# A change to a kernel

A Trainium2 kernel in Tile. Each change is traced through the code before it is run; then its result is given, and at the end why.

## The inputs

From the reference program:

~~~python
D_MODEL = 1024
BATCH = 1
SEQ = 512
DEPTH = 1
ATTN_HEADS = 8
ATTN_KV_HEADS = 2
ATTN_GROUP = ATTN_HEADS // ATTN_KV_HEADS
HEAD_DIM = 64
WINDOW = 128
BLOCK = 128
NUM_BUCKETS = 32
MAX_DISTANCE = 128
GLA_HEADS = 4
GLA_KEY_DIM = D_MODEL // 2
GLA_VAL_DIM = D_MODEL
GLA_HEAD_K = GLA_KEY_DIM // GLA_HEADS
GLA_HEAD_V = GLA_VAL_DIM // GLA_HEADS
GLA_GATE_RANK = 16
GLA_GATE_TAU = 16.0
GLA_CHUNK = 64
D_FF = -(-8 * D_MODEL // (3 * 256)) * 256
PLE_DIM = 256
EPS = 1e-6
SPLITS = (ATTN_HEADS * HEAD_DIM, ATTN_KV_HEADS * HEAD_DIM, ATTN_KV_HEADS * HEAD_DIM,
          GLA_KEY_DIM, GLA_KEY_DIM, GLA_VAL_DIM, GLA_GATE_RANK, GLA_VAL_DIM,
          D_MODEL, D_MODEL)
D_IN = (ATTN_HEADS * HEAD_DIM + 2 * ATTN_KV_HEADS * HEAD_DIM + 2 * GLA_KEY_DIM
        + 2 * GLA_VAL_DIM + GLA_GATE_RANK + 2 * D_MODEL)
kernel_name = "hybrid_swa_gla_gated_merge"
_first_inputs = setup_inputs
_narrow_inputs = setup_inputs
~~~

The reference program's inputs, by name, type and shape:

~~~text
x: float32 [1, 512, 1024]
p: float32 [1, 1, 512, 256]
w_in: float32 [1, 1024, 5904]
w_gk2: float32 [1, 16, 512]
b_gk: float32 [1, 512]
sinks: float32 [1, 8]
rel_table: float32 [32, 8]
w_proj_attn: float32 [1, 512, 1024]
w_proj_gla: float32 [1, 1024, 1024]
gla_norm: float32 [1, 256]
w_out: float32 [1, 1024, 1024]
norm_mix: float32 [1, 1024]
norm_ffn: float32 [1, 1024]
w_ffn_in: float32 [1, 1024, 5632]
w_ffn_out: float32 [1, 2816, 1024]
norm_ple: float32 [1, 1024]
w_ple_gate: float32 [1, 1024, 1024]
w_ple: float32 [1, 256, 1024]
norm_final: float32 [1024]
~~~

## The kernel

This version passes the check below. Parts that the changes do not touch are left out, as marked.

~~~python
from contextlib import ExitStack, nullcontext
from itertools import chain
import concourse.bass as bass
import concourse.tile as tile
from concourse import mybir
from concourse.masks import make_identity
from concourse._compat import with_exitstack
F32 = mybir.dt.float32
F32R = mybir.dt.float32r
U8 = mybir.dt.uint8
AF = mybir.ActivationFunctionType
ALU = mybir.AluOpType
AX = mybir.AxisListType
P = 128
S = 512
D = 1024
NT = S // P
KD = D // P
EPS = 1e-6
SMALL = (16, 8, 4, 2, 1)
NB = 384
NEG = -1e30
C_QA, C_KA, C_VA = 0, 512, 640
C_QG, C_KG, C_VG = 768, 1280, 1792
C_GK, C_OG, C_GA, C_GG = 2816, 2832, 3856, 4880
D_FF = 2816
# ... lines 27 to 53 left out
):
# ... lines 55 to 62 left out
    cpool = ctx.enter_context(tc.tile_pool(name="cpool", bufs=1))
    big = ctx.enter_context(tc.tile_pool(name="big", bufs=16))
    wp = ctx.enter_context(tc.tile_pool(name="wp", bufs=4))
    tp = ctx.enter_context(tc.tile_pool(name="tp", bufs=8))
    sm = ctx.enter_context(tc.tile_pool(name="sm", bufs=4))
    psum = ctx.enter_context(tc.tile_pool(name="psum", bufs=8, space=bass.MemoryType.PSUM))
    dram = ctx.enter_context(tc.tile_pool(name="dram", bufs=1, space=bass.MemoryType.DRAM))
    ALL = slice(None)
    def tok(t):
        return slice(t * P, (t + 1) * P)
    def a8(name, shape=(P, 4, S), dt=F32):
        return big.tile(list(shape), dt, tag="a8", name=name)
    def t2(name, shape=(P, 512), dt=F32):
        return tp.tile(list(shape), dt, tag="t2", name=name)
    def bank(name):
        return psum.tile([P, 512], F32, tag="ps", name=name)
    class Split:
        def __init__(self, name, n=KD):
            self.hi = [a8(f"{name}_h{i}", dt=F32R) for i in range(-(-n // 4))]
            self.lo = [a8(f"{name}_l{i}", dt=F32R) for i in range(-(-n // 4))]
        def part(self, i, *at):
            return self.hi[i][(ALL,) + at], self.lo[i][(ALL,) + at]
        def rows(self, k):
            return self.part(k // 4, k % 4, ALL)
        def tile(self, k, t):
            return self.part(k // 4, k % 4, tok(t))
    def split(dst, src, scale=None, eng=nc.vector):
        hi, lo = dst
        if scale is None:
            ins = nc.scalar.copy(hi, src)
            eng.tensor_tensor(out=lo, in0=src, in1=hi.bitcast(F32), op=ALU.subtract)
        else:
            ins = nc.scalar.activation(hi, src, AF.Copy, scale=scale)
            nc.vector.scalar_tensor_tensor(
                out=lo, in0=src, scalar=scale, in1=hi.bitcast(F32), op0=ALU.mult, op1=ALU.subtract
            )
        return ins.ins
    def mm3(ps, l, r, first, last, more=False):
        kw = dict(skip_group_check=True) if more else {}
        nc.tensor.matmul(ps, lhsT=l[0], rhs=r[0], start=first, stop=False, **kw)
        nc.tensor.matmul(ps, lhsT=l[0], rhs=r[1], start=False, stop=False, **kw)
        nc.tensor.matmul(ps, lhsT=l[1], rhs=r[0], start=False, stop=last, **kw)
    wk = w_in.rearrange("(k p) c -> p k c", p=P)
    wpa = w_proj_attn.rearrange("(g t d) c -> g d t c", g=2, d=64)
# ... lines 107 to 113 left out
    def u_quad(name, mat, c0):
        units.append((name, None, [[((ALL,), mat[:, 4 * kh : 4 * kh + 4, c0 : c0 + 256])] for kh in range(2)]))
    def u_rows(name, mat, k0, n, c0, ncol=512, per=2):
        for u in range(n // per):
            k = k0 + per * u
            units.append((f"{name}{u}", (per, ncol), [((ALL,), mat[:, k : k + per, c0 : c0 + ncol])]))
    for u in range(4):
        ks = slice(2 * u, 2 * u + 2)
        units.append(
            (
                f"v0{u}",
# ... lines 125 to 131 left out
    u_rows("v2", wk, 0, KD, C_VG + 512, 256, 4)
    units.append(("ka", (KD, 128), [((ALL,), wk[:, :, C_KA : C_KA + 128])]))
    u_rows("v1", wk, 0, KD, C_VG)
    for i in range(2):
        for kh in range(2):
            pieces = []
            for g in range(2):
                c0 = C_QA + (4 * g + 2 * i) * 64
                pieces.append(((ALL, ALL, slice(128 * g, 128 * g + 128)), wk[:, 4 * kh : 4 * kh + 4, c0 : c0 + 128]))
            units.append((f"qa{i}{kh}", (4, 256), pieces))
    for i in range(4):
        u_quad(f"qk{i}", wk, C_QG + 256 * i)
    for i in range(4):
        u_quad(f"og{i}", wk, C_OG + 256 * i)
    for i in range(4):
        u_rows(f"ga{i}", wk, 0, KD, C_GA + 256 * i, 256, 4)
        units.append(
            (
                f"pa{i}",
# ... lines 151 to 157 left out
        u_rows(f"pg{i}", wpg, 0, KD, 256 * i, 256, 4)
    for i in range(2):
        u_rows(f"wo{i}", wo, 0, KD, 512 * i)
    for i in range(2):
        u_rows(f"pl{i}", wpl, 0, 2, 512 * i)
    FFN = ((0, 8), (8, 8), (16, 6))
    for gi, (f0, nf) in enumerate(FFN):
        for i in range(nf // 2):
            u_quad(f"fg{gi}{i}", wfi, (f0 + 2 * i) * P)
            u_quad(f"fu{gi}{i}", wfi, D_FF + (f0 + 2 * i) * P)
        for i in range(2):
            u_rows(f"fo{gi}{i}", wfo, f0, nf, 512 * i)
    GATE = ((0, 512, 2), (512, 256, 4), (768, 256, 4))
    for i, (c0, ncol, per) in enumerate(GATE):
        u_rows(f"gt{i}", wpgt, 0, KD, c0, ncol, per)
    class Weights:
        RAW, WS, SUMS, AHEAD = 4, 2, 5, 2
        POOL = ("qk",)
        def __init__(self):
            self.raw, self.whole, self.sums, self.ready = [], [], {}, []
            self.pos = 0
            self.after = None
            self.loads, self.parts = [], []
            for name, shape, pieces in units:
                if shape is None:
                    self.loads += [None] * (len(self.loads) % 2)
                first = len(self.loads)
                if shape is None:
                    self.loads += [(f"{name}r{kh}", (4, 256), src) for kh, src in enumerate(pieces)]
                    self.parts += [(f"{name}.{j}", ("cols", j), first) for j in range(4)]
                else:
                    self.loads.append((f"{name}r", shape, pieces))
                    self.parts.append((name, ("all", 0), first))
        def load_to(self, i):
            while len(self.raw) <= min(i, len(self.loads) - 1):
                n = len(self.raw)
                if n % 2 == 0:
                    self.whole.append(wp.tile([P, 2, 1024], F32, tag="raw", name=f"raw{n // 2}", bufs=self.RAW // 2))
                if self.loads[n] is None:
                    self.raw.append(None)
                    continue
                name, (kt, ncol), pieces = self.loads[n]
                t = self.whole[-1][:, n % 2, 0 : kt * ncol].rearrange("p (k c) -> p k c", k=kt)
                for dst, src in pieces:
                    self.dma = nc.sync.dma_start(t[dst], src)
                self.raw.append(t)
        def sums_to(self, i):
            for name, (kind, j), r in self.parts[: i + 1]:
                if kind == "all" or j or r in self.sums:
                    continue
                def sub(out, a, b, op=ALU.subtract, eng=nc.gpsimd):
                    with tc.issue_after(self.after) if self.after else nullcontext():
                        eng.tensor_tensor(out=out, in0=a, in1=b, op=op)
                self.load_to(r + 1)
                s31, s24 = self.sums[r] = [wp.tile([P, 2, 4, P], F32, tag="ws", name=f"{name}s{i}", bufs=self.WS) for i in range(2)]
                w = self.whole[r // 2]
                at = lambda o, step: bass.AP(tensor=w.tensor, offset=w.offset + o, ap=[list(w.ap[0]), [step, 2], [256, 4], [1, P]])
                sub(s31, at(0, 1024 + P), at(P, 0), eng=nc.vector)
                sub(s24[:, 0], s31[:, 1], self.raw[r][:, :, 0:P], ALU.add)
                sub(s24[:, 1], self.raw[r + 1][:, :, 0:P], s24[:, 0])
        def split_to(self, i):
            while len(self.ready) <= min(i, len(self.parts) - 1):
                n = len(self.ready)
                name, (kind, j), r = self.parts[n]
                self.load_to(r + 1 if kind == "cols" else r)
                shape = {"all": self.loads[r][1], "cols": (1 if j == 3 else 2, 4, P)}[kind]
                w = tuple(wp.tile([P, *shape], F32R, tag=f"w{x}", name=f"{name}_{x}") for x in "hl")
                at = lambda *k: (w[0][(ALL,) + k], w[1][(ALL,) + k])
                if kind == "all" and name[:2] == "gt":
                    kt, ncol = shape
                    raw = self.raw[r]
                    for k in range(kt):
                        split(at(k), raw[:, k, :], scale=gple[:, int(name[3:]) * kt + k, :])
                elif name[:2] == "qa":
                    src = self.raw[r].rearrange("p k (g e d) -> p k e g d", g=2, e=2)
                    for i in range(2):
                        split(tuple(x[:, :, tok(i)].rearrange("p k (g d) -> p k g d", g=2) for x in w), src[:, :, i])
                elif kind == "all":
                    split(w, self.raw[r], eng=nc.gpsimd if name == "v01" else nc.vector)
                elif j == 0 and name[:2] not in self.POOL:
                    split(w, self.whole[r // 2].rearrange("p h (k c) -> p h k c", k=4)[:, :, :, 0:P])
                elif j == 0:
                    for kh in range(2):
                        split(at(kh), self.raw[r + kh][:, :, 0:P], eng=nc.gpsimd if kh else nc.vector)
                elif j == 3:
                    split(at(0), self.raw[r + 1][:, :, P:], eng=nc.gpsimd if name[:2] in self.POOL else nc.vector)
                else:
                    self.sums_to(n)
                    split(w, self.sums[r][2 - j])
                self.ready.append(w)
                self.load_to(r + self.RAW)
        def take(self, name, ahead=AHEAD):
            assert self.parts[self.pos][0] == name, (self.parts[self.pos][0], name)
            self.split_to(self.pos + ahead)
            if ahead:
                self.sums_to(self.pos + self.SUMS)
            self.pos += 1
            return self.ready[self.pos - 1]
    W = Weights()
    def aside(dst, src):
        with tc.issue_after(W.dma.ins):
            nc.sync.dma_start(dst, src)
    ident = cpool.tile([P, P], F32, name="ident")
    make_identity(nc, ident)
    mhalf = cpool.tile([P, 1], F32, name="mhalf")
    nc.gpsimd.memset(mhalf, -0.5)
    junk = cpool.tile([P, 512], mybir.dt.bfloat16, name="junk")
    def gain_tile(dst, g):
        nc.gpsimd.dma_start(dst, g.rearrange("(o d) -> o d", o=1).broadcast_to([P, D]))
        return [(dst, ALL)]
    def rsqrt(a, name):
        r = sm.tile([P, 1], F32, tag="rstd", name=name)
        return r, nc.gpsimd.tensor_tensor(out=r, in0=a, in1=mhalf, op=ALU.pow)
    def mean_eps(ss, n, name, eps=EPS):
        r = sm.tile([P, 1], F32, tag="ms", name=name)
        nc.vector.tensor_scalar(out=r, in0=ss, scalar1=1.0 / n, scalar2=eps, op0=ALU.mult, op1=ALU.add)
        return r
    def add_mean(ss, n, rest, name):
        r = sm.tile([P, 1], F32, tag="ms2", name=name)
        nc.vector.scalar_tensor_tensor(out=r, in0=ss, scalar=1.0 / n, in1=rest, op0=ALU.mult, op1=ALU.add)
        return r
    def norm_a(src, gain, xn, name):
        s2 = sm.tile([P, 2], F32, tag="s2", name=name)
        for i in range(2):
            nc.scalar.activation(junk, src[:, i * 512 : (i + 1) * 512], AF.Square, accum_out=s2[:, i : i + 1])
        m = add_mean(s2[:, 1:2], D, mean_eps(s2[:, 0:1], D, name + "m"), name + "n")
        r, ins = rsqrt(m, name + "r")
        for g, cs in gain:
            nc.vector.scalar_tensor_tensor(out=xn[:, cs], in0=src[:, cs], scalar=r, in1=g, op0=ALU.mult, op1=ALU.mult)
        return ins
    x0 = [a8(f"x0_{i}", (P, 2, D)) for i in range(2)]
    xn = a8("xn0", (P, 2, D))
    raw = [a8(f"hr{kh}") for kh in range(2)]
    g8 = t2("g8", (KD, P))
    first = nc.sync.dma_start(x0[0][:, 0, 0:512], x[tok(0), 0:512])
    nc.scalar.dma_start(x0[0][:, 0, 512:1024], x[tok(0), 512:1024])
    nc.scalar.dma_start(g8, norm_mix.rearrange("(k d) -> k d", d=P))
    for t in range(1, NT):
        with tc.issue_after(first.ins):
            W.load_to(min(2 * t - 1, 3))
        with tc.issue_after(W.dma.ins):
            first = nc.sync.dma_start(x0[t // 2][:, t % 2, :], x[tok(t), :])
    ones = t2("ones", (P, 512), mybir.dt.bfloat16)
    nc.vector.memset(ones, 1.0)
    idle = bank("idle")
    def warm(n):
        for _ in range(n):
            ins = nc.tensor.matmul(idle, lhsT=ones[:, 0:P], rhs=ones, start=True, stop=True)
        return ins.ins
    gmix = cpool.tile([P, KD, 1], F32, name="gmix")
    ps = bank("gT")
    with tc.issue_after(warm(5)):
        ins = nc.tensor.transpose(out=ps[:, 0:KD], in_=g8, identity=ident[0:KD, 0:KD])
    nc.vector.tensor_copy(gmix[:, :, 0], ps[:, 0:KD])
    with tc.issue_after(ins.ins):
        warm(6)
    class HQuads(Split):
        def sums(self):
            (r11, r12), (r21, r22) = ((r[:, :, 0:256], r[:, :, 256:512]) for r in raw)
            self.t = {}
            for x, o, a, b in (("t1", r11, r11, r12), ("t3", r12, r22, r12), ("t2", r22, r22, r11), ("t4", r21, r21, r22)):
                self.t[x] = a8(f"h_{x}", (P, 2, 4, 256), F32R)
                minus = x == "t3"
                nc.vector.tensor_tensor(out=o, in0=a, in1=b, op=ALU.add if minus else ALU.subtract)
                split((self.t[x][:, 0], self.t[x][:, 1]), o, scale=-1.0 if minus else None)
                yield
        def q(self, x):
            if x[0] == "t":
                return self.t[x][:, 0], self.t[x][:, 1]
            return self.part(int(x[1]) - 1, ALL, slice(256 * (int(x[2]) - 1), 256 * int(x[2])))
    hT = HQuads("h")
    kv = a8("kv", (P, 2, 512))
    k_aT = kv[:, 0, :]
    v_a = kv[:, 1, :].rearrange("p (t d) -> p t d", t=NT)
    v_g = [a8(f"v_g{i}", (P, NT, 512)) for i in range(2)]
    gple = cpool.tile([P, KD, 1], F32, name="gple")
    gk_low = cpool.tile([P, NT, 16], F32, name="gk_low")
    def n0a(t):
        src, dst, name = x0[t // 2][:, t % 2, :], xn[:, t % 2, :], f"n0_{t}"
        s2 = sm.tile([P, 2], F32, tag="s2", name=name)
        nc.scalar.activation(junk, src[:, 0:512], AF.Square, accum_out=s2[:, 0:1])
        if t:
            sq = nc.scalar.activation(junk, src[:, 512:1024], AF.Square, accum_out=s2[:, 1:2])
        else:
            sq = nc.vector.scalar_tensor_tensor(
                out=dst[:, 512:1024], in0=src[:, 512:1024], scalar=1.0, in1=src[:, 512:1024],
                op0=ALU.mult, op1=ALU.mult, accum_out=s2[:, 1:2],
            )
        m = add_mean(s2[:, 1:2], D, mean_eps(s2[:, 0:1], D, name + "m"), name + "n")
        r, _ = rsqrt(m, name + "r")
        nc.vector.tensor_scalar_mul(dst[:, 0:512], src[:, 0:512], r)
        return nc.scalar.activation(dst[:, 512:1024], src[:, 512:1024], AF.Copy, scale=r).ins
    def n0b(t):
        for half in range(2):
            ps = bank(f"n0_{t}t{half}")
            for j in range(4):
                nc.tensor.transpose(out=ps[:, tok(j)], in_=xn[:, t % 2, tok(half * 4 + j)], identity=ident)
            dst = raw[half][:, :, tok(t)]
            nc.vector.tensor_tensor(
                out=dst, in0=ps.rearrange("p (j t) -> p j t", j=4),
                in1=gmix[:, 4 * half : 4 * half + 4, :].broadcast_to([P, 4, P]), op=ALU.mult,
            )
            ins = split(hT.part(half, ALL, tok(t)), dst)
        return ins
    def tok_mms(ps, w, lhs, t, k0, nk, ncol, first, last):
        for k in range(nk):
            mm3(
                ps[:, :ncol],
                lhs.tile(k0 + k, t),
                (w[0][:, k, :], w[1][:, k, :]),
                first and k == 0,
                last and k == nk - 1,
            )
    def v0_evac(t, ps):
        nc.scalar.copy(v_a[:, t, :], ps[:, 0:128])
        nc.vector.tensor_copy(v_g[1][:, t, 256:512], ps[:, 128:384])
        return nc.vector.tensor_copy(gk_low[:, t, :], ps[:, 384:400]).ins
    with tc.issue_after(n0a(0)):
        W.split_to(0)
    with tc.issue_after(n0b(0)):
        n0a(1)
        W.split_to(1)
    us = []
    for t in range(NT):
        ps = bank(f"v0ps{t}")
        for u in range(4):
            if t == 0:
                us.append(W.take(f"v0{u}", 0))
            tok_mms(ps, us[u], hT, t, 2 * u, 2, 400, u == 0, u == 3)
            if u == 0 and t + 2 < NT:
                last = n0a(t + 2)
            if u == 3 and t + 1 < NT:
                n0b(t + 1)
            if t == NT - 1 and u >= 1:
                with tc.high_priority(offset=1000):
                    W.split_to(W.pos + u - 1)
        done = v0_evac(t, ps)
    bgk = cpool.tile([P, 4], F32, name="bgk")
    glag = cpool.tile([P, 2], F32, name="glag")
    sink = cpool.tile([P, 8], F32, name="sink")
    nsink = cpool.tile([P, 8], F32, name="nsink")
    rt = cpool.tile([32, 8], F32, name="rt")
# ... lines 400 to 413 left out
    nbgk = cpool.tile([P, 4], F32, name="nbgk")
    masks = cpool.tile([P, 6, 32], U8, name="masks")
    with tc.issue_after(done):
        nc.vector.tensor_copy(rts, rt.unsqueeze(1).broadcast_to([32, 16, 8]))
        nc.vector.tensor_scalar_mul(glag, glag, 0.5)
        nc.vector.tensor_scalar_mul(nsink, sink, -1.0)
        nc.vector.tensor_scalar_mul(nbgk, bgk, -1.0)
        nc.vector.tensor_copy(masks, mraw)
    def tok_inner(name, lhs, k0, nk, ncol, evac, per=2):
        nu = nk // per
        pss = [bank(f"{name}ps{t}") for t in range(NT)]
        for u in range(nu):
            w = W.take(f"{name}{u}")
            for t in range(NT):
                tok_mms(pss[t], w, lhs, t, k0 + per * u, per, ncol, u == 0, u == nu - 1)
                if u == nu - 1:
                    evac(t, pss[t])
                if t % 2:
                    yield
    def tok_outer(name, lhs, k0, nk, ncol, evac, per=2, order=(0, 1, 2, 3)):
        nu = nk // per
        ws = [W.take(f"{name}{u}", 0) for u in range(nu)]
        for t in order:
            ps = bank(f"{name}ps{t}")
            for u in range(nu):
                tok_mms(ps, ws[u], lhs, t, k0 + per * u, per, ncol, u == 0, u == nu - 1)
                if u == nu - 1:
                    evac(t, ps)
                if t == order[-1]:
                    W.split_to(W.pos + u)
                if u % 2:
                    yield
    def fm_mms(ps, w, cols, rhs, k0, nk, first, last):
        for k in range(nk):
            mm3(ps, (w[0][:, k, cols], w[1][:, k, cols]), rhs.rows(k0 + k), first and k == 0, last and k == nk - 1)
    def quad_pair(name, act, c, evac):
        pa, pb, pc = (bank(f"{name}p{x}") for x in "abc")
        H = (slice(0, 256), slice(256, 512))
        def product(ps, w, i, x, first=True):
            hi, lo = act.q(x)
            for k in range(4):
                mm3(ps, (w[0][:, i, k, :], w[1][:, i, k, :]), (hi[:, k, :], lo[:, k, :]), first and k == 0, k == 3, not first)
        def add(out, a, b):
            with tc.high_priority(offset=1000):
                nc.vector.tensor_tensor(out=out, in0=a, in1=b, op=ALU.add)
        def copy(out, a):
            with tc.high_priority(offset=1000):
                nc.scalar.copy(out, a)
        part = t2(f"{name}u"), t2(f"{name}v")
        p1, u2, u3, u4 = (part[i // 2][:, H[i % 2]] for i in range(4))
        run = pa[:, H[0]]
        w = W.take(f"{name}.0")
        product(run, w, 0, "b11")
        copy(p1, run)
        product(pb[:, H[0]], w, 1, "b21")
        add(c[0][:, H[0]], pb[:, H[0]], p1)
        yield
        w = W.take(f"{name}.1")
        product(run, w, 0, "t2", False)
        copy(u2, run)
        product(pc[:, H[0]], w, 1, "b22")
        add(u4, pc[:, H[0]], u2)
        yield
        w = W.take(f"{name}.2")
        product(run, w, 0, "t3", False)
        copy(u3, run)
        product(pb[:, H[1]], w, 1, "t1")
        add(c[0][:, H[1]], pb[:, H[1]], u4)
        evac(0)
        add(c[1][:, H[1]], pb[:, H[1]], u3)
        yield
        w = W.take(f"{name}.3")
        product(run, w, 0, "t4", False)
        copy(c[1][:, H[0]], run)
        evac(1)
        yield
    def fm_pair(name, act, evac):
        pss = [bank(f"{name}p{x}") for x in "ab"]
        for kh in range(2):
            w = W.take(f"{name}{kh}")
            for e in range(2):
                fm_mms(pss[e], w, tok(e), act, 4 * kh, 4, kh == 0, kh == 1)
                if kh:
                    evac(e, pss[e])
                yield
    def drive(stream, other=None, rate=1):
        for _ in stream:
            if other is not None:
                for _ in range(rate):
                    next(other, None)
    drive(tok_inner("v2", hT, 0, KD, 256, lambda t, ps: nc.scalar.copy(v_g[1][:, t, 0:256], ps[:, 0:256]), 4))
    ps = bank("bias_ps")
    nc.tensor.matmul(ps[:, 0:NB], lhsT=rts.rearrange("b r h -> b (r h)"), rhs=oh[0:32, 0:NB], start=True, stop=True)
    bv = t2("bv")
    nc.vector.tensor_tensor(out=bv[:, 0:NB], in0=ps[:, 0:NB], in1=band[:, 0:NB], op=ALU.add)
    bvd = dram.tile([16, 8, NB], F32, name="bvd")
    nc.gpsimd.dma_start(bvd.rearrange("r h u -> (r h) u"), bv[:, 0:NB])
    bias = a8("bias", (P, 8, 256))
    for a in range(P // 16):
        bsrc = bass.AP(tensor=bvd.tensor, offset=bvd.offset + 127 - 16 * a, ap=[[8 * NB - 1, 16], [NB, 8], [1, 256]])
        nc.gpsimd.dma_start(bias[16 * a : 16 * a + 16], bsrc)
    qa = a8("qa")
    qs = []
    k4 = a8("k4", (P, 4, 512), F32R)
    ks, kl = [k4[:, g, :] for g in range(2)], [k4[:, 2 + g, :] for g in range(2)]
    half = (slice(0, 64), slice(64, 128))
    for g in range(2):
        nc.gpsimd.memset(kl[g][half[1 - g]].bitcast(F32), 0.0)
    def stack_k():
        for g in range(2):
            split((ks[g][half[g]], kl[g][half[g]]), k_aT[half[g]], eng=nc.gpsimd)
            nc.sync.dma_start(ks[g][half[1 - g]].bitcast(F32), ks[g][half[g]].bitcast(F32))
    def stack_q(i):
        if not qs:
            qs.extend(a8(f"qs{g}", dt=F32R) for g in range(2))
        t = slice(2 * i, 2 * i + 2)
        for g in range(2):
            q = qa[half[g], t, P:]
            split((qs[g][half[g], t, P:], q.bitcast(F32R)), q, eng=nc.gpsimd if g else nc.vector)
            nc.sync.dma_start(qs[g][half[1 - g], t, P:].bitcast(F32), q)
    def attn_proj():
        w = W.take("ka")
        ps = bank("kaps")
        for kh in range(2):
            fm_mms(ps, (w[0][:, 4 * kh : 4 * kh + 4], w[1][:, 4 * kh : 4 * kh + 4]), ALL, hT, 4 * kh, 4, kh == 0, kh == 1)
            if kh:
                nc.scalar.copy(k_aT, ps)
                stack_k()
            yield
        yield from tok_inner("v1", hT, 0, KD, 512, lambda t, ps: nc.scalar.copy(v_g[0][:, t, :], ps))
    def attn_q():
        for i in range(2):
            yield from fm_pair(f"qa{i}", hT, lambda e, ps: nc.scalar.copy(qa[:, 2 * i + e, :], ps))
            stack_q(i)
    G, E = a8("G"), a8("E")
# ... lines 549 to 578 left out
    vd = dram.tile([2, P, NT * 512], F32, name="vd")
    decay = log_decay()
    ap = attn_proj()
    for _ in range(4):
        next(ap)
    aside(vd[1], v_g[1].rearrange("p t d -> p (t d)"))
    drive(ap, decay, 2)
    for _ in decay:
        pass
    aside(vd[0], v_g[0].rearrange("p t d -> p (t d)"))
    Gd = dram.tile([P, 4 * S], F32, name="Gd")
    aside(Gd, G.rearrange("p h t -> p (h t)"))
    drive(attn_q(), hT.sums())
    oaT = Split("oa", 0)
    oaT.hi, oaT.lo = qs[:1], qs[1:]
    s_all = a8("s_all", (P, 2, 4, 256))
    def attention():
# ... lines 596 to 598 left out
        def spans(n):
            nk = 1 if n == 0 else 2
            return nk, nk * P, (n + 1 - nk)
        def scores(j):
# ... lines 603 to 606 left out
            for pair in range(2):
                ps = bank(f"sc{j}{pair}").rearrange("p (a b) -> p a b", a=2)
                keys = slice(kb * P, (n + 1) * P)
                for a in range(2):
# ... lines 611 to 614 left out
                    q = qs[g][:, h, tok(n)]
                    nc.tensor.matmul(ps[:, a, :w], lhsT=q, rhs=ks[g][:, keys], start=True, stop=False)
                    nc.tensor.matmul(ps[:, a, :w], lhsT=q, rhs=kl[g][:, keys], start=False, stop=True)
                hs = slice(g * 4 + 2 * pair, g * 4 + 2 * pair + 2)
                nc.vector.scalar_tensor_tensor(
                    out=s[:, 2 * pair : 2 * pair + 2, :], in0=ps[:, :, :w], scalar=0.125, in1=bias[:, hs, 256 - w : 256],
                    op0=ALU.mult, op1=ALU.add,
                )
            mx = sm.tile([P, 4], F32, tag="mx", name=f"mx{j}")
            nc.vector.tensor_reduce(out=mx, in_=s, axis=AX.X, op=ALU.max, negate=True)
            sk = sink[:, 4 * g : 4 * g + 4]
            nm = sm.tile([P, 4], F32, tag="nm", name=f"nm{j}")
            nc.vector.tensor_tensor(out=nm, in0=mx, in1=nsink[:, 4 * g : 4 * g + 4], op=ALU.min)
            dl = sm.tile([P, 4], F32, tag="dl", name=f"dl{j}")
            nc.vector.tensor_tensor(out=dl, in0=sk, in1=nm, op=ALU.add)
            es = sm.tile([P, 4], F32, tag="es", name=f"es{j}")
            nc.scalar.activation(es, dl, AF.Exp)
            su = sm.tile([P, 4], F32, tag="su", name=f"su{j}")
            for a in range(4):
                nc.scalar.activation(s[:, a, :], s[:, a, :], AF.Exp, bias=nm[:, a : a + 1], accum_out=su[:, a : a + 1])
            de = sm.tile([P, 4], F32, tag="de", name=f"de{j}")
            nc.vector.tensor_add(de, su, es)
            rd = sm.tile([P, 4], F32, tag="rd", name=f"rd{j}")
# ... lines 638 to 640 left out
        def transposes(j):
            n, g = items[j]
            nk, w, kb = spans(n)
            s = s_all[:, j % 2, :, :w]
            pTs[j] = []
            for b in range(nk):
                pst = bank(f"pt{j}{b}")
                for a in range(4):
                    nc.tensor.transpose(out=pst[:, tok(a)], in_=s[:, a, tok(b)], identity=ident)
                pT = t2(f"pT{j}{b}")
                nc.scalar.copy(pT, pst)
                pTs[j].append(pT)
        def values(j):
            n, g = items[j]
# ... lines 655 to 663 left out
            if g:
                split(oaT.part(0, ALL, tok(n)), pov[n].rearrange("p (t q) -> p t q", t=4))
        for j in range(len(items) + 1):
            if j < len(items):
                scores(j)
                yield
# ... lines 670 to 678 left out
    sild = dram.tile([8, P, 512], F32, name="sild")
    def gla_qk():
        for i in range(4):
            yield from quad_pair(f"qk{i}", hT, [kq[i % 2][:, e, 1 - i // 2, :] for e in range(2)], lambda e: None)
    def gla_gate(pairs):
        gw = a8(f"gw{pairs[0]}")
        for i in pairs:
            c = [gw[:, 2 * (i % 2) + e, :] for e in range(2)]
            def evac(e):
                aside(sild[2 * i + e], c[e])
            yield from quad_pair(f"og{i}", hT, c, evac)
# ... lines 690 to 692 left out
    TAU = -1.0 / 16.0
    ogd = dram.tile([8, P, 512], F32, name="ogd")
    Gs = {}
    def load_decay(h):
        Gs[h] = t2(f"G{h}")
        aside(Gs[h], Gd[:, 512 * h : 512 * h + 512])
# ... lines 699 to 701 left out
    def gla_head(h):
# ... lines 703 to 709 left out
        dsc = sm.tile([P, NT, 32], F32, tag="dsc", bufs=2, name=f"dsc{h}")
        nc.gpsimd.memset(dsc, 0.0)
        nc.gpsimd.memset(sc, 0.0)
        Z = {}
# ... lines 714 to 726 left out
        def small(i, l, r):
            ps = bank(f"lv{h}_{i}")[:, 0 : NT * 32].rearrange("p (c t) -> p c t", c=NT)
            for c in range(NT):
                for b in range(0, P, 32):
                    at = slice(c * P + b, c * P + b + 32)
                    nc.tensor.matmul(ps[b : b + 32, c, :], lhsT=l[:, at], rhs=r[:, at], start=True, stop=True)
            nc.vector.copy_predicated(
                out=dsc, mask=masks[:, i, :].unsqueeze(1).broadcast_to([P, NT, 32]), data=ps
            )
# ... lines 736 to 762 left out
        dcy = sm.tile([P, NT], F32, tag="dcy", name=f"dcy{h}")
# ... lines 764 to 787 left out
        def update(c):
            pu = bank(f"u{h}{c}")
            nc.tensor.matmul(pu[:, 0:256], lhsT=kdt[:, tok(c)], rhs=v_[:, c, :], start=True, stop=True)
            new = sm.tile([P, 256], F32, tag="state", bufs=2, name=f"st{h}{c}")
            if c == 0:
                nc.scalar.copy(new, pu[:, 0:256])
            else:
                nc.vector.scalar_tensor_tensor(
                    out=new, in0=state[-1], scalar=dcy[:, c : c + 1], in1=pu[:, 0:256], op0=ALU.mult, op1=ALU.add
                )
            state.append(new)
        def output(c):
            po = bank(f"o{h}{c}")
            nc.tensor.matmul(po[:, 0:256], lhsT=sc[:, c, :], rhs=v_[:, c, :], start=True, stop=(c == 0))
            if c:
                nc.tensor.matmul(po[:, 0:256], lhsT=qd[:, tok(c)], rhs=state[c], start=False, stop=True)
            ss = sm.tile([P, 1], F32, tag="ss", name=f"os{h}{c}")
            nc.scalar.activation(junk[:, 0:256], po[:, 0:256], AF.Square, accum_out=ss)
            r, _ = rsqrt(mean_eps(ss, 256, f"om{h}{c}", EPS * P), f"or{h}{c}")
            nc.scalar.activation(v_[:, c, :], po[:, 0:256], AF.Copy, scale=r)
# ... lines 808 to 830 left out
        for j in range(2):
# ... lines 832 to 836 left out
            nc.vector.scalar_tensor_tensor(
                out=o, in0=ps, scalar=glag[:, j : j + 1], in1=sl[:, j, :], op0=ALU.mult, op1=ALU.mult
            )
            aside(ogd[k], o)
        yield
    def gla():
        live, h, age = [], 0, 0
        while live or h < 4:
            if h < 4 and (not live or age >= 7):
                live.append(gla_head(h))
                h, age = h + 1, 0
            for g in list(live):
                if next(g, "end") == "end":
                    live.remove(g)
            age += 1
            yield
    def times_gate(out, t, y, eng=nc.vector):
        eng.scalar_tensor_tensor(out=out, in0=t, scalar=1.0, in1=y, op0=ALU.add, op1=ALU.mult)
    mgd = dram.tile([4, 2, 2, P, 512], F32, name="mgd")
    def gates_a():
        for i in range(4):
            sgs = [gw[:, 2 * (i % 2) + e, :] for e in range(2)]
            yield from fm_pair(f"ga{i}", hT, lambda e, ps: nc.scalar.activation(sgs[e], ps, AF.Tanh, scale=0.5))
            w = W.take(f"pa{i}")
            for e in range(2):
                f = 2 * i + e
                ps = bank(f"yaps{f}")
                fm_mms(ps, w, tok(e), oaT, 0, 4, True, True)
                times_gate(sgs[e], sgs[e], ps)
                aside(mgd[i, 0, e], sgs[e])
                yield
    lin = chain(att, gla())
    drive(gla_gate((2, 3)), lin)
    gw = a8("gw")
    drive(gates_a(), lin)
    mx = Split("mx")
    def gates_g():
        for i in range(4):
            c = [t2(f"sgg{i}{e}") for e in range(2)]
            def evac(e, ps):
                nc.scalar.activation(c[e], ps, AF.Tanh, scale=0.5)
                aside(mgd[i, 1, e], c[e])
            yield from fm_pair(f"gg{i}", hT, evac)
    def og_splits():
        for i in range(2):
            o = a8(f"ogr{i}")
            aside(o, ogd[4 * i : 4 * i + 4].rearrange("k p t -> p k t"))
            for h in range(2):
                ks_ = slice(2 * h, 2 * h + 2)
                split(ogT.part(i, ks_, ALL), o[:, ks_, :])
                yield
    gg = gates_g()
    for _ in range(4):
        next(gg)
        next(lin, None)
    for _ in lin:
        pass
    ogT = Split("og")
    ogs = og_splits()
    drive(gg, ogs)
    for _ in ogs:
        pass
    for i in range(4):
# ... lines 900 to 902 left out
        c = [t2(f"yg{i}{e}") for e in range(2)]
        def evac(e, ps):
            times_gate(c[e], mg[:, 1, e], ps)
            nc.vector.tensor_tensor(out=c[e], in0=c[e], in1=mg[:, 0, e], op=ALU.add)
            split(mx.rows(2 * i + e), c[e])
        drive(fm_pair(f"pg{i}", ogT, evac))
    class Quads:
        def __init__(self, name):
            self.name = name
            self.qs = {x: a8(f"{name}_{x}", (P, 2, 4, 256), F32R) for x in ("b11", "b21", "b22", "t1", "t2", "t3", "t4")}
            self.banks = {}
        def q(self, x):
            return self.qs[x][:, 0], self.qs[x][:, 1]
        def transposes(self, xn, t):
            b = []
            for kh in range(2):
                ps = bank(f"{self.name}t{t}{kh}")
                for j in range(4):
                    nc.tensor.transpose(out=ps[:, tok(j)], in_=xn[:, tok(4 * kh + j)], identity=ident)
                b.append(ps)
            self.banks[t] = b
        def column(self, t):
            def put(x, src, scale=None):
                q = self.qs[x]
                split((q[:, 0, :, tok(t)], q[:, 1, :, tok(t)]), src.rearrange("p (k s) -> p k s", k=4), scale)
            def diff(x, a, b, minus=False):
                d = t2(f"{self.name}{x}{t}")
                nc.vector.tensor_tensor(out=d, in0=a, in1=b, op=ALU.add if minus else ALU.subtract)
                put(x, d, -1.0 if minus else None)
                return d
            (b11, b21), (b12, b22) = self.banks.pop(t), self.banks.pop(t + 2)
            put("b11", b11)
            put("b21", b21)
# ... lines 936 to 943 left out
    def xrow(t):
        return xr[t // 2][:, t % 2, :]
    for t in range(NT):
        nc.gpsimd.dma_start(xrow(t), x[tok(t), :])
    gffn = a8("gffn", (P, D))
    gffn = gain_tile(gffn, norm_ffn)
    pin = a8("pin", (P, NT, 256))
    nc.gpsimd.dma_start(pin, p.rearrange("(t p) d -> p t d", p=P))
    def add_x(i, then=None):
        def evac(t, ps):
            dst = xrow(t)[:, i * 512 : (i + 1) * 512]
            with tc.high_priority(offset=2000):
                nc.vector.scalar_tensor_tensor(out=dst, in0=ps, scalar=0.5, in1=dst, op0=ALU.mult, op1=ALU.add)
            if then is not None:
                then(t)
        return evac
    class Normed:
        def __init__(self, gain, name, order):
            self.gain, self.name, self.order = gain, name, order
            self.xn = a8(f"{name}xn", (P, 2, D))
            self.hT = Quads(name)
        def at(self, t):
            return self.xn[:, self.order.index(t) % 2, :]
        def then(self, t):
            with tc.high_priority(offset=2000):
                ins = norm_a(xrow(t), self.gain, self.at(t), f"{self.name}{t}").ins
            W.after = W.after or ins
            i = self.order.index(t)
            if i:
                self.done(self.order[i - 1])
            if i == 3:
                self.hT.column(0)
        def done(self, t):
            self.hT.transposes(self.at(t), t)
            if t == 3:
                self.hT.column(1)
    pT_ = a8("pT", (P, 2, 2, S), F32R)
    def p_transposed():
        for k in range(2):
            ps = bank(f"pt{k}")
            for t in range(NT):
                nc.tensor.transpose(out=ps[:, tok(t)], in_=pin[:, t, tok(k)], identity=ident)
            split((pT_[:, 0, k, :], pT_[:, 1, k, :]), ps)
            yield
    class PT:
        def tile(self, k, t):
            return pT_[:, 0, k, tok(t)], pT_[:, 1, k, tok(t)]
    drive(tok_inner("wo0", mx, 0, KD, 512, add_x(0)), p_transposed())
    h2 = Normed(gffn, "h2", (0, 2, 1, 3))
    drive(tok_outer("wo1", mx, 0, KD, 512, add_x(1, h2.then), order=h2.order))
    pwd = dram.tile([NT, P, D], F32, name="pwd")
    def p_proj():
        for i in range(2):
            def evac(t, ps):
                o = t2(f"pl{i}{t}o")
                nc.scalar.mul(o, ps, 0.5)
                aside(pwd[t, :, 512 * i : 512 * i + 512], o)
            yield from tok_inner(f"pl{i}", PT(), 0, 2, 512, evac)
    pp = p_proj()
    next(pp)
    next(pp)
    h2.done(NT - 1)
    drive(pp)
    xT = Split("xT")
    r3, part = {}, {}
    def x_half(i):
        for t in (0, 1, 2, 3):
            ps = bank(f"xt{i}{t}")
            for j in range(4):
                nc.tensor.transpose(out=ps[:, tok(j)], in_=xrow(t)[:, tok(4 * i + j)], identity=ident)
            split(xT.part(i, ALL, tok(t)), ps.rearrange("p (j t) -> p j t", j=4))
            ss = sm.tile([P, 1], F32, tag="s2", name=f"x{i}{t}s")
            nc.scalar.activation(junk, xrow(t)[:, 512 * i : 512 * i + 512], AF.Square, accum_out=ss)
            if i == 0:
                part[t] = cpool.tile([P, 1], F32, name=f"x3{t}")
                nc.vector.tensor_scalar(out=part[t], in0=ss, scalar1=4.0 / D, scalar2=4.0 * EPS, op0=ALU.mult, op1=ALU.add)
            else:
                m = add_mean(ss, D / 4, part[t], f"x{i}{t}m")
                r3[t] = cpool.tile([P, 1], F32, name=f"r3{t}")
                nc.gpsimd.tensor_tensor(out=r3[t], in0=m, in1=mhalf, op=ALU.pow)
            yield
    for gi, (f0, nf) in enumerate(FFN):
        act = Split(f"act{gi}", nf)
        def inner():
            for i in range(nf // 2):
                gs, us = ([t2(f"{x}{gi}{i}{e}") for e in range(2)] for x in "gu")
                def silu(e):
                    nc.scalar.activation(gs[e], gs[e], AF.Silu)
                def mult(e):
                    nc.vector.tensor_tensor(out=us[e], in0=us[e], in1=gs[e], op=ALU.mult)
                    split(act.rows(2 * i + e), us[e])
                yield from quad_pair(f"fg{gi}{i}", h2.hT, gs, silu)
                yield from quad_pair(f"fu{gi}{i}", h2.hT, us, mult)
        def add_x2(i):
            def evac(t, ps):
                dst = xrow(t)[:, 512 * i : 512 * i + 512]
                nc.vector.tensor_tensor(out=dst, in0=ps, in1=dst, op=ALU.add)
            return evac
        drive(inner())
        drive(tok_inner(f"fo{gi}0", act, 0, nf, 512, add_x2(0)))
        last_half = tok_inner(f"fo{gi}1", act, 0, nf, 512, add_x2(1))
        if gi < len(FFN) - 1:
            drive(last_half)
        else:
            drive(last_half, x_half(0), 1)
    yt = a8("yt", (P, 2, D))
    pw = [a8(f"pw{i}", (P, NT, 512)) for i in range(2)]
    for i in range(2):
        aside(pw[i], pwd.rearrange("t p d -> p t d")[:, :, 512 * i : 512 * i + 512])
    gfin = gain_tile(a8("gfin", (P, D)), norm_final)
    part2, rs = {}, {}
    def finish(t):
        y = yt[:, t % 2, :]
        nc.scalar.activation(y[:, 0:384], xrow(t)[:, 0:384], AF.Copy, scale=rs[t])
        nc.vector.tensor_scalar_mul(y[:, 384:1024], xrow(t)[:, 384:1024], rs[t])
        nc.sync.dma_start(out[tok(t), :], y)
    def ple_evac(i):
        c0, ncol, _ = GATE[i]
        def evac(t, ps):
            cs = slice(c0, c0 + ncol)
            xs = xrow(t)[:, cs]
            sg = t2(f"sgp{i}{t}")[:, :ncol]
            sig = nc.scalar.activation(sg, ps[:, :ncol], AF.Tanh, scale=r3[t])
            times_gate(sg, sg, pw[c0 // 512][:, t, c0 % 512 : c0 % 512 + ncol])
            nc.vector.tensor_tensor(out=xs, in0=xs, in1=sg, op=ALU.add)
            ss = sm.tile([P, 1], F32, tag="ss", name=f"nf{t}{i}s")
            nc.scalar.activation(junk[:, :ncol], xs, AF.Square, accum_out=ss)
            if i == 0:
                part2[t] = cpool.tile([P, 1], F32, name=f"nf{t}")
                nc.vector.tensor_scalar(out=part2[t], in0=ss, scalar1=1.0 / D, scalar2=EPS, op0=ALU.mult, op1=ALU.add)
            elif i == 1:
                nc.vector.scalar_tensor_tensor(
                    out=part2[t], in0=ss, scalar=1.0 / D, in1=part2[t], op0=ALU.mult, op1=ALU.add
                )
            else:
                m = add_mean(ss, D, part2[t], f"nf{t}m")
                r, _ = rsqrt(m, f"nf{t}r")
            nc.vector.tensor_tensor(out=xs, in0=xs, in1=gfin[0][0][:, cs], op=ALU.mult)
            if i == 2:
                if t:
                    with tc.issue_after(sig.ins):
                        finish(t - 1)
                rs[t] = r
                if t == NT - 1:
                    finish(t)
        return evac
    later = x_half(1)
    for i, (c0, ncol, per) in enumerate(GATE):
        if i == 0:
            drive(tok_inner(f"gt{i}", xT, 0, KD, ncol, ple_evac(i), per), later, 1)
        else:
            drive(tok_outer(f"gt{i}", xT, 0, KD, ncol, ple_evac(i), per))
_INS = [
    "x", "p", "w_in", "w_gk2", "b_gk", "sinks", "rel_table", "w_proj_attn", "w_proj_gla", "gla_norm",
    "w_out", "norm_mix", "norm_ffn", "w_ffn_in", "w_ffn_out", "norm_ple", "w_ple_gate", "w_ple", "norm_final",
]
def _shape_constants():
# ... lines 1101 to 1107 left out
    bucket = np.where(d < 16, d, np.minimum(large, 31))
    onehot = ((np.arange(32)[:, None] == bucket[None, :]) & valid[None, :]).astype(np.float32)
    band = np.repeat(np.where(valid, 0.0, NEG).astype(np.float32)[None, :], 8, axis=0)
    s = np.arange(P)[:, None]
    t = s // 32 * 32 + np.arange(32)[None, :]
    ms = [(s // (2 * b) == t // (2 * b)) & (s // b % 2 == 0) & (t // b % 2 == 1) for b in SMALL] + [s == t]
    masks = np.stack(ms, axis=1).astype(np.float32)
    return {"c_onehot": onehot, "c_band": band, "c_masks": np.ascontiguousarray(masks)}
def kernel(**inputs):
    import numpy as np
    import concourse.bacc as bacc
    from concourse.bass_utils import run_bass_kernel_spmd
    nc = bacc.Bacc("TRN2", target_bir_lowering=False, num_devices=1)
    arrays, args = {}, []
    for name in _INS:
# ... lines 1123 to 1125 left out
    for name, a in arrays.items():
        args.append(nc.dram_tensor(name, a.shape, mybir.dt.from_np(a.dtype), kind="ExternalInput").ap())
    args.append(nc.dram_tensor("out", (1, S, D), F32, kind="ExternalOutput").ap())
    with tile.TileContext(nc) as tc:
        hybrid_layer(tc, *args)
    r = run_bass_kernel_spmd(nc, [arrays], core_ids=[0])
    return r.results[0]["out"]
~~~

## The check

Each version is built for the chip and then run in the instruction-level simulator with its race detector on. The run must end, and the outputs must be finite and agree with the reference within bounds. A version can fail by a data race, a semaphore race, a deadlock, NaN or inf, wrong values, a read of memory that it has not written, or a refusal by the build. The simulator fills memory that was never written with NaN and refuses most reads of bytes that still belong to an earlier tile. Tile gives a tile its slot at its first write; tiles of one tag take their slots in the order in which the code first writes them, while other ready work may be reordered; a deadlock over slots is found when the kernel is built. The race detector takes semaphore waits and drains, with what follows from them, as order. Queue order serves between TensorE's matmuls and transposes, except in the row-tile case below; on another engine it does not order a compute instruction's write after an earlier compute instruction's read, whatever the distance. It also counts as data races, when nothing orders them, two engines on one PSUM bank and 32-partition quadrant, reads included; two matmuls from different row tiles of one tiling mode into one bank and quadrant; and two Pool instructions in which different Q7 cores both read or both write the same 16 partitions, the cores being counted from each operand's start partition. A wait on an engine's compute instruction covers its earlier compute instructions. Most reads of SBUF or PSUM bytes last written under another tensor's name are refused, padding included.

## Change 1, to the kernel above

~~~diff
--- before.py
+++ after.py
@@ -188,10 +188,14 @@
                 else:
                     self.loads.append((f"{name}r", shape, pieces))
                     self.parts.append((name, ("all", 0), first))
+        def far(self, i):
+            return i < len(self.loads) and self.loads[i] is not None and self.loads[i][0][0] == "f"
         def load_to(self, i):
             while len(self.raw) <= min(i, len(self.loads) - 1):
                 n = len(self.raw)
-                if n % 2 == 0:
+                if False:
+                    self.whole.append(a8(f"raw{n // 2}", (P, 2, 1024)))
+                elif n % 2 == 0:
                     self.whole.append(wp.tile([P, 2, 1024], F32, tag="raw", name=f"raw{n // 2}", bufs=self.RAW // 2))
                 if self.loads[n] is None:
                     self.raw.append(None)
@@ -446,7 +450,15 @@
     def fm_mms(ps, w, cols, rhs, k0, nk, first, last):
         for k in range(nk):
             mm3(ps, (w[0][:, k, cols], w[1][:, k, cols]), rhs.rows(k0 + k), first and k == 0, last and k == nk - 1)
-    def quad_pair(name, act, c, evac):
+    def flush(late):
+        while late:
+            late.pop(0)()
+    def quad_pair(name, act, c, evac, late=None):
+        def done(e):
+            if late is None:
+                evac(e)
+            else:
+                late.append(lambda: evac(e))
         pa, pb, pc = (bank(f"{name}p{x}") for x in "abc")
         H = (slice(0, 256), slice(256, 512))
         def product(ps, w, i, x, first=True):
@@ -471,6 +483,7 @@
         w = W.take(f"{name}.1")
         product(run, w, 0, "t2", False)
         copy(u2, run)
+        flush(late)
         product(pc[:, H[0]], w, 1, "b22")
         add(u4, pc[:, H[0]], u2)
         yield
@@ -479,13 +492,14 @@
         copy(u3, run)
         product(pb[:, H[1]], w, 1, "t1")
         add(c[0][:, H[1]], pb[:, H[1]], u4)
-        evac(0)
+        done(0)
         add(c[1][:, H[1]], pb[:, H[1]], u3)
         yield
         w = W.take(f"{name}.3")
         product(run, w, 0, "t4", False)
         copy(c[1][:, H[0]], run)
-        evac(1)
+        flush(late)
+        done(1)
         yield
     def fm_pair(name, act, evac):
         pss = [bank(f"{name}p{x}") for x in "ab"]
@@ -1026,21 +1040,26 @@
         act = Split(f"act{gi}", nf)
         def inner():
             for i in range(nf // 2):
-                gs, us = ([t2(f"{x}{gi}{i}{e}") for e in range(2)] for x in "gu")
-                def silu(e):
+                gs = [t2(f"g{gi}{i}{e}") for e in range(2)]
+                us = []
+                def silu(e, gs=gs):
                     nc.scalar.activation(gs[e], gs[e], AF.Silu)
-                def mult(e):
+                def mult(e, i=i, gs=gs, us=us):
                     nc.vector.tensor_tensor(out=us[e], in0=us[e], in1=gs[e], op=ALU.mult)
                     split(act.rows(2 * i + e), us[e])
-                yield from quad_pair(f"fg{gi}{i}", h2.hT, gs, silu)
-                yield from quad_pair(f"fu{gi}{i}", h2.hT, us, mult)
+                yield from quad_pair(f"fg{gi}{i}", h2.hT, gs, silu, late)
+                us += [t2(f"u{gi}{i}{e}") for e in range(2)]
+                yield from quad_pair(f"fu{gi}{i}", h2.hT, us, mult, late)
         def add_x2(i):
             def evac(t, ps):
                 dst = xrow(t)[:, 512 * i : 512 * i + 512]
                 nc.vector.tensor_tensor(out=dst, in0=ps, in1=dst, op=ALU.add)
             return evac
-        drive(inner())
-        drive(tok_inner(f"fo{gi}0", act, 0, nf, 512, add_x2(0)))
+        with tc.manual_schedule(engines={nc.scalar.engine, nc.vector.engine, nc.gpsimd.engine}):
+            W.after, late = None, []
+            drive(inner())
+            flush(late)
+            drive(tok_inner(f"fo{gi}0", act, 0, nf, 512, add_x2(0)))
         last_half = tok_inner(f"fo{gi}1", act, 0, nf, 512, add_x2(1))
         if gi < len(FFN) - 1:
             drive(last_half)
~~~

### Trace

1. Hunks in order.
 - `far` is added, and `if False:` stands in front of the raw allocation. The live branch is still `wp.tile(... tag="raw" ... bufs=self.RAW // 2)`, two slots.
 - `flush` and `done` are added to `quad_pair` with `late=None`.
 - `flush(late)` comes after `copy(u2, run)`. `evac(0)` becomes `done(0)`, and `evac(1)` becomes `flush(late)` then `done(1)`.
 - `inner` builds `us` later and binds `gs`, `us`, `i` as defaults.
 - The FFN loop wraps `drive(inner())`, `flush(late)` and the first `tok_inner` in `tc.manual_schedule` for ScalarE, VectorE and GpSimd, after `W.after, late = None, []`.
 - Tags concerned: t2 (8 slots), raw (2), ws (2), wh and wl (4 each).

2. `far` is never called and `if False` never runs, so raw allocation does not change. It stays at two `[P, 2, 1024]` tiles.

3. Do callers without `late` change? With `late=None`, `while late` is false and `done(e)` calls `evac(e)` at once. qk and og keep their order.

4. Are the late calls correct in value?
 - Group 0, i=0, fg: `done(0)` queues silu(0) in part .2. It runs in part .3, after both halves of gs[0] were written (.0 and .2).
 - silu(1) is queued at the end of .3 and runs in fu's .1, after gs[1] got H[1] in .2 and H[0] in .3.
 - mult(0) runs in fu's .3, and mult(1) in the next fg's .1 or in the final `flush(late)`.
 - `us += [...]` extends the same list that `mult` holds as its default, so `us[e]` exists by then. `act` is rebound only after the flush of its group. Values close.

5. Do the t2 tiles fit inside the region, taken serially? The first writes go fg u, gs0, fg v, gs1, fu u, us0, fu v, us1. The carried-over pair gs1, us1 lives until the next .1, beside fg u' and gs0'. The peak is about six of eight. Inside the region alone this closes; tiles still held from before the region remain to be counted.

6. ws under a fixed order: at `take` of j=3 of quad q, sums of quad q+2 are emitted. s31 takes the slot freed by the j=1 split of quad q+1. s24, on GpSimd, waits for the j=2 split of quad q+1, which is emitted one take later on ScalarE and VectorE. For fg and fu the j=0 and j=3 splits do not use GpSimd, so only GpSimd stalls there and the other two engines go on. No cycle arises.

7. raw under a fixed order. Let B be the part index of the first fg quad's j=0, so pl00 is B-2 and pl10 is B-1.
 - Let L be the load index of pl00. From og on the loads are ga 2 each, pa 1 each, gg 2 each, pg 2 each, wo 8, so L is even. The first fg quad has loads L+2 and L+3 (one raw tile), the first fu quad L+4 and L+5, the second fg quad L+6 and L+7.
 - In `tok_outer("wo1")` the takes use ahead 0. On the last t, `W.split_to(W.pos + u)` with pos = B-2 and u = 0..3 emits splits B-2 to B+1.
 - Split B ends with `self.load_to(r + self.RAW)` = L+6, so `self.dma` is now the load of L+6.

8. What does load L+6 wait for? It opens a third raw tile beside the tiles of loads L+2/L+3 and L+4/L+5, with two slots. The L+2/L+3 tile is read by the sums, by split B, and by the j=3 split: `split(at(0), self.raw[r + 1][:, :, P:], ...)`, part B+3. The other tile is needed even later. So load L+6 waits for split B+3.

9. When is B+3 emitted? take(pl00) reaches B, take(pl10) B+1, take of fg .0 B+2, and take of fg .1 B+3. Thus its `nc.scalar.copy(hi, src)` is traced inside the region, after `copy(p1, run)` of part .0.

10. What holds t2 at that point? `p_proj` makes `o = t2(f"pl{i}{t}o")` for i = 0, 1 and t = 0..3, which is eight tiles. Each is read by `aside(pwd[...], o)`, which is `with tc.issue_after(W.dma.ins): nc.sync.dma_start`. Does a later, smaller `W.dma` apply? No load is emitted between split B and these asides: sums at pl10 call `load_to` for L+5, already loaded. So all eight stores sit behind load L+6 on the sync queue, and none of the eight slots can be released before L+6 is issued.

11. The first t2 write after them is p1, in `part[0]`, by `nc.scalar.copy(out, a)`. Column's temporaries are written before the last four o tiles and must be released for them, so they leave no spare slot. p1 is a ninth holder and waits for one of the o tiles.

12. Following the ring:
 - p1's copy waits for a slot from an o store.
 - The store waits for load L+6 on the sync queue.
 - Load L+6 waits for the raw slot freed by split B+3.
 - Split B+3's ScalarE copy stands behind p1's copy in the kept code order.

 Before the change ScalarE could take B+3's copy first: its wh slot needs only pl10's matmuls. `manual_schedule` names ScalarE, which removes that freedom. `high_priority` around `copy` does not put B+3 ahead of p1.

13. Correction to step 5: the count inside the region is right, but the eight o tiles enter it still held, so the first write there already has no slot.

14. Other places, briefly. `W.after = None` only drops a queue edge on GpSimd sums. Engine legality is unchanged: silu on ScalarE, mult on VectorE, both on SBUF. PSUM banks and their readers are the same, only in a fixed order.

15. The ring at the first fg quad involves no timing: slot counts, the sync queue edge and ScalarE's fixed order make it. The remaining uncertainty is how strictly the builder keeps the order in `manual_schedule`. The expected outcome is that the build finds no instruction able to proceed and reports a deadlock over slots.

Verdict before the run: it deadlocks (chance of passing: 13 in 100).

### Result

The version deadlocked.

~~~text
DeadlockException: Deadlock detected!
Tile raw37_4649 (needed by I-4650, InstDMACopy from kernel.py::206) is waiting for a slot of tag 'raw' of pool 'wp' (bufs=2); all of that tag's slots are held by raw35_4480, raw36_4626.
Tile fg00u_4846 (needed by I-4864, InstTensorCopy from kernel.py::473) is waiting for a slot of tag 't2' of pool 'tp' (bufs=8); all of that tag's slots are held by pl00o_4722, pl01o_4731, pl02o_4740, pl03o_4749, pl10o_4801, pl11o_4810, pl12o_4819, pl13o_4828.
If the tiles on a line above must be live at the same time, raise bufs= for their tag or give some of them another tag.
  line 1148, in kernel: with tile.TileContext(nc) as tc:
~~~

## Trying a fix

Step 12 found it: raw37 is load L+6, barred by raw35 and raw36; pl00o to pl13o fill all eight t2 slots, so fg00u waits. The repair frees the pwd stores from W.dma: fewest lines, no extra SBUF, and the fixed order of the region stays.

~~~diff
--- before.py
+++ after.py
@@ -1012,5 +1012,5 @@
                 o = t2(f"pl{i}{t}o")
                 nc.scalar.mul(o, ps, 0.5)
-                aside(pwd[t, :, 512 * i : 512 * i + 512], o)
+                nc.sync.dma_start(pwd[t, :, 512 * i : 512 * i + 512], o)
             yield from tok_inner(f"pl{i}", PT(), 0, 2, 512, evac)
     pp = p_proj()
~~~

The stores then depend only on their o tiles, so they can be queued while raw37 waits, and fg00u gets a slot. Split B+3 follows p1 and releases raw35. Inside the region t2 peaks at about six of eight, and ws and raw slots are freed by splits traced earlier, or by ones that wait for nothing stalled. The main risk is a second ring among ws, raw and PSUM slots under the fixed order, hidden until now. Chance of passing: 80 in 100.

The patched version passed the check.

The pass confirms that freeing the eight stores from the load breaks the ring, and that no second ring over slots follows; the patched version was not run on a chip. The patch cures the fault and keeps the whole change. It gives up the rule that these stores follow the newest weight load on the sync queue. Tracing the first `fg` quad before the region is another place to mend, untested here.

## Why change 1 failed

The rule is that, on an engine held to code order, a slot's release must not depend on an instruction that stands behind the one waiting for that slot. Here `tc.issue_after(W.dma.ins)` in `aside` carries that dependence from the stores to the prefetch, and `tc.manual_schedule(...)` holds ScalarE. The kernel before the change had the same `tc.issue_after(W.dma.ins)` in `aside` but no `tc.manual_schedule(...)`, so there ScalarE could take the j == 3 split before `copy(p1, run)`.

On a chip. The build stops while the instructions are being ordered, so no program exists and nothing reaches a chip.

The trace in hindsight. Steps 7 to 12 decided it, and they hold. The message prints the two slot waits; the two queue edges, of the stores on sync and of ScalarE, come from the code.

Step 11 leaned on `column`, partly left out; the holders in the message settle that none of its temporaries remains. Step 7 counted the loads of `gg` from its takes, since its unit lines are left out, and the message's numbering agrees.

Step 15's doubt, how strictly `manual_schedule` keeps the order, is settled as far as this deadlock needs. The patched version passed with the region intact, so the kept order alone did not cause the deadlock: it needed the queue edge of the stores as well.

To carry over. When an engine is pinned to code order over part of a Tile kernel, list the tiles still held at the start of that part. For each, check whether its release waits, directly or through other slots and queue edges, on an instruction of the pinned engine that stands behind the one needing the slot.
